# A change to a kernel

A Trainium2 kernel in raw Bass. Each change is traced through the code before it is run; then its result is given, and at the end why.

## The inputs

From the reference program:

~~~python
D_MODEL = 1024
BATCH = 1
SEQ = 512
DEPTH = 1
N_MIXERS = 2
N_ATTN_LAYERS = (DEPTH + N_MIXERS - 1) // N_MIXERS
N_FOURIER_LAYERS = DEPTH // N_MIXERS
N_DIFF_HEADS = 8
DIFF_HEAD_DIM = D_MODEL // N_DIFF_HEADS // 2
DIFF_V_DIM = 2 * DIFF_HEAD_DIM
Q_BLOCK = 128
N_FOURIER_GROUPS = 4
FOURIER_GROUP_DIM = D_MODEL // N_FOURIER_GROUPS
N_EXPERT_GROUPS = 4
EXPERTS_PER_GROUP = 4
N_EXPERTS = N_EXPERT_GROUPS * EXPERTS_PER_GROUP
EXPERT_TOP_K = 2
D_EXPERT = D_MODEL // 2
N_ADA = 6
ADA_INIT_SCALE = 0.5
EPS = 1e-6
DEPTH_2 = 2
N_ATTN_HEADS = 8
HEAD_DIM = D_MODEL // 16
ATTN_DIM = N_ATTN_HEADS * HEAD_DIM
FORGET_BIAS_MEAN = 3.0
POOL_WINDOWS = (2, 4, 8, 16)
N_POOL_GROUPS = len(POOL_WINDOWS)
POOL_GROUP_DIM = D_MODEL // 8
POOL_DIM = N_POOL_GROUPS * POOL_GROUP_DIM
EVEN_IN_DIM = 3 * ATTN_DIM + N_ATTN_HEADS + POOL_DIM
EVEN_MIX_DIM = ATTN_DIM + POOL_DIM
CONV_DIM = D_MODEL
CONV_WIDTH = 31
D_FF = 2816
FFN_CONV_WIDTH = 3
N_EVEN = (DEPTH_2 + 1) // 2
def setup_inputs(seed=0):
    out = dict(first_inputs(seed))
    for name, value in second_inputs(seed + 1).items():
        if name != "x":
            out[name + "_2"] = value
    return out
def setup_inputs(seed=0):
    import zlib
    import numpy as np
    out = dict(_drawn_inputs(seed))
    spreads = {}
    factors = {'norm_mix': 5.969,
     'norm_ffn': 4.306,
     'attn_lam_q1': 200.0,
     'attn_lam_k1': 53.16,
     'attn_lam_q2': 8.0,
     'attn_lam_k2': 8.0,
     'attn_subln': 6.316,
     'router_group_b': 8.0,
     'router_expert_b': 8.0,
     'even_q_norm_g_2': 6.118,
     'even_k_norm_g_2': 4.964,
     'odd_dw_b_2': 3.254,
     'odd_ln_b_2': 6.627,
     'ffn_conv_b_2': 3.172}
    for name, (base, spread) in spreads.items():
        noise = np.random.default_rng([zlib.crc32(name.encode()), seed]).standard_normal(out[name].shape)
        drawn = base * np.exp(spread * noise) if base else spread * noise
        out[name] = __import__('jax').numpy.asarray(drawn.astype(out[name].dtype))
    for name, factor in factors.items():
        out[name] = (out[name] * factor).astype(out[name].dtype)
    return out
~~~

## The kernel

This version passes the check below. Parts that the changes do not touch are left out, as marked.

~~~python
from contextlib import ExitStack
import concourse.bass as bass
from concourse import mybir
F32 = mybir.dt.float32
F32R = mybir.dt.float32r
I32 = mybir.dt.int32
U32 = mybir.dt.uint32
ALU = mybir.AluOpType
ACT = mybir.ActivationFunctionType
AX = mybir.AxisListType
P = 128
T = 512
NT = T // P
D = 1024
KC = D // P
H = 8
DH = 64
NE = 16
# ... lines 19 to 28 left out
PARTS_M = 6
AHEAD_M = 4
FIELDS = 5
# ... lines 32 to 37 stand in the diff
A_GROUPS = 32 // SLOTS
STREAM_B = 180
POOL_TAPS = 9
# ... lines 41 to 46 left out
LAST_TAPS = TAPS - SHIFTS * LAST_SETS
# ... lines 48 to 76 left out
class Stream:
# ... lines 78 to 80 left out
        self.before = before
# ... lines 82 to 84 left out
    def load(self, sp, i, c, src_i=None):
# ... lines 86 to 90 left out
    def split_hi(self, act, i, c):
# ... lines 92 to 94 left out
        act.activation(self.hi[:, s, :], self.raw[:, s, :], ACT.Copy).then_inc(self.hi_done, 1)
    def split_lo(self, dve, i, c):
        s = c % SLOTS
        dve.wait_ge(self.hi_done, i * SLOTS + (c + 1))
        dve.tensor_tensor(self.lo[:, s, :], self.raw[:, s, :], self.hi[:, s, :].bitcast(F32),
                          ALU.subtract).then_inc(self.lo_done, 1)
# ... lines 101 to 107 left out
class ExpertStream:
# ... lines 109 to 118 left out
    def split_hi(self, act, base, lap, c):
        loaded, before = self.loaded[c % RING]
        act.wait_ge(loaded, lap * 16 + (before + 16 * (c // RING + 1)))
        act.wait_ge(self.used, base + (c + 1))
        act.activation(self.hi[c % PARTS_M], self.ring[:, c % RING], ACT.Copy).then_inc(self.hi_done, 1)
    def split_lo(self, dve, base, c):
        dve.wait_ge(self.hi_done, base + (c + 1))
        dve.tensor_tensor(self.lo[c % PARTS_M], self.ring[:, c % RING], self.hi[c % PARTS_M].bitcast(F32),
                          ALU.subtract).then_inc(self.lo_done, 1)
# ... lines 128 to 133 left out
def build(nc, a, out):
    ctx = ExitStack()
    with ctx:
        def sb(name, shape, dt=F32, stack=ctx):
            return stack.enter_context(nc.sbuf_tensor(name, shape, dt))
# ... lines 139 to 143 left out
        with ExitStack() as st:
            h_hi = sb("h_hi", [P, KC, T], F32R, stack=st)
            h_lo = sb("h_lo", [P, KC, T], F32R, stack=st)
            raw = sb("raw", [P, SLOTS, 1024], stack=st)
# ... lines 148 to 154 stand in the diff
        scale2 = sb("scale2", [P, KC])
        gain_e = sb("gain_e", [P, KC])
        scrap = sb("scrap", [P, 2])
        at_p = tmp
# ... lines 159 to 164 left out
        src_e = sb("src_e", [P, 2], U32)
        dst_e = sb("dst_e", [P, 2], U32)
# ... lines 167 to 213 left out
        with ExitStack() as st:
            gv_hi = sb("gv_hi", [P, FC, T], F32R, stack=st)
            gv_lo = sb("gv_lo", [P, FC, T], F32R, stack=st)
        with ExitStack() as st:
            with ExitStack() as st2:
                act_out = sb("act_out", [P, KC, T], stack=st2)
# ... lines 220 to 226 left out
            shifted = sb("shifted", [P, 2, GROUPS, SHIFTS * (LAST_SETS - 1) + T], stack=st)
            glu = sb("glu", [P, 2, TAPS - 1 + T], stack=st)
# ... lines 229 to 239 stand in the diff
            rms_t = e_x0[:, 0:4 * P].rearrange("p (n c) -> p n c", n=4)
            gain_sq = e_x0[:, 4 * P:4 * P + 32 * KC].rearrange("p (k c) -> p k c", k=KC)
# ... lines 242 to 247 left out
            e_y0 = sb("e_y0", [P, D], stack=st)
            m_hi = sb("m_hi", [P, PARTS_M - SLOTS, 1024], F32R, stack=st)
            m_lo = sb("m_lo", [P, PARTS_M - SLOTS, 1024], F32R, stack=st)
            e_x = [e_x0, sb("e_x1", [P, D], stack=st)]
            e_y = [e_y0, sb("e_y1", [P, D], stack=st)]
            onehot = sb("onehot", [P, 2, NT, P], F32R, stack=st)
# ... lines 254 to 259 left out
            numbers = sb("numbers", [P, 2, 2, NT], stack=st)
            slot_table = sb("slot_table", [P, NE, FIELDS], stack=st)
# ... lines 262 to 270 stand in the diff
            wr_part = e_y0[:, 0:KC * (NG + NE)].rearrange("p (k n) -> p k n", k=KC)
# ... lines 272 to 278 stand in the diff
        def o_bank(h):
            return SSQ if h < 5 or h == H - 1 else h - 5
# ... lines 281 to 293 left out
        LAM_AT = T - 2
        STEPS = NT * H
# ... lines 296 to 302 stand in the diff
        def PR(name, i=0, w=None):
            s = PARAM[name]
            return param[:, s] if w is None else param[:, s.start + i:s.start + i + w]
        def PR_at(name, i, per=1, off=0):
            s = PARAM[name]
            at = i * per + (s.start + off)
            return param[:, at:at + 1] if isinstance(i, int) else param[:, bass.ds(at, 1)]
# ... lines 310 to 317 left out
        sm = ExpertStream(sem, a["w_m"], ring, [w_hi[:, s] for s in range(SLOTS)] + [m_hi[:, s] for s in range(PARTS_M - SLOTS)],
# ... lines 319 to 328 left out
        lam_step, lam_mm, lam_e = sems("lam_step lam_mm lam_e")
# ... lines 330 to 333 left out
        h_turned, h_tok_done, shift_done, h_stored, router_mm = sems("h_turned h_tok_done shift_done h_stored router_mm")
        wr_step, bias_mm, gain_diag_done, shift_in, std_split = sems("wr_step bias_mm gain_diag_done shift_in std_split")
        route, route_sel, route_exp, rounds_done = sems("route route_sel route_exp rounds_done")
        onehot_done, slots_done, slot_idx, iota_done, idx_ready = sems("onehot_done slots_done slot_idx iota_done idx_ready")
        first_turned, first_hi, first_lo = lam_mm, bias_mm, wr_step
        e_turned, e_hi_done, e_lo_done = sems("e_turned e_hi_done e_lo_done")
        silu_done, hid_done, hid_turned, hid_hi_done, hid_lo_done = sems(
# ... lines 341 to 346 stand in the diff
        wf_hi_done, f_mm, f_copied = lam_e, v_mm, cond_done
        wf_done = sem("wf_done")
# ... lines 349 to 351 left out
        c_stored, c_spread = in_c, y_loaded
# ... lines 353 to 370 left out
        def _(sp):
# ... lines 372 to 399 left out
            sp.dma_start(s_dram.rearrange("o (p k) -> p (o k)", k=KC), mod[:, 3 * KC:4 * KC]).then_inc(shift_in, 16)
            sp.wait_ge(shift_in, 16)
            sp.dma_start(shift_read[:], s_dram.broadcast_to([P, D])).then_inc(shift_in, 16)
            def store_tokens(t):
                sp.wait_ge(h_tok_done, t + 1)
# ... lines 405 to 410 stand in the diff
                sm.load(sp, 0, 0, c)
            store_tokens(2)
# ... lines 413 to 416 left out
            n_rounds = sp.value_load(rounds[0:1, 0:1], min_val=1, max_val=NT)
            with sp.Fori(1, n_rounds * NE) as n:
                e = n & (NE - 1)
# ... lines 420 to 429 stand in the diff
                    sp.dma_start(y_tok[:, choice, t], y_dram[row:row + P]).then_inc(y_loaded[t], 16)
            for c in range(SLOTS):
# ... lines 432 to 435 left out
            def spread_neg_c(h):
                if h >= 4:
                    sp.wait_ge(g_free, 2 * NT * (h // 2 - 1))
                sp.dma_start(nck[:, h % 4], c_dram[h:h + 1].broadcast_to([P, T])).then_inc(c_spread[h % 4], 16)
# ... lines 440 to 478 left out
        def _(act):
            norm = [0]
            def rms_square(n, j, k, ready=None, src=x, sem=x_new):
# ... lines 482 to 486 left out
                act.activation(tmp[:, j % 4], src[:, k], ACT.Square).then_inc(sq_done, 1)
# ... lines 488 to 513 left out
            def hi_parts(at, bias=None, after={}):
                for k in range(KC):
                    act.wait_ge(t_done, at + k + 1)
                    if bias is None:
                        ins = act.activation(h_hi[:, k], tmp[:, k % 4], ACT.Copy)
                    else:
                        ins = act.activation(h_hi[:, k], tmp[:, k % 4], ACT.Identity, bias=bias(k))
# ... lines 521 to 634 left out
            for t in range(NT):
                act.activation(std_of[:, t], std, ACT.Copy, scale=C("pick", t * P, 1)).then_inc(std_split, 1)
            act.activation(scrap[:, 1:2], ones[:, 0:1], ACT.Exp)
            act.wait_ge(rstd_done, 2)
            for t in range(NT):
                act.wait_ge(h_turned, t + 1)
                act.activation(h_tok[:, t].rearrange("p (b c) -> p b c", b=2), ps[:, turned_at(t):turned_at(t) + 2], ACT.Copy,
                               scale=r_tok[:, t:t + 1]).then_inc(h_tok_done, 1)
                if t < 2:
                    act.wait_ge(route_sel, t + 1)
                    act.activation((r44[:, 1], r4[:, 9])[t], (r44[:, 0], r4[:, 8])[t], ACT.Exp).then_inc(route_exp, 1)
            act.sem_inc(silu_done, 1)
            act.sem_inc(y_evicted, 1)
            act.wait_ge(rounds_done, 1)
            n_rounds = act.value_load(rounds[0:1, 0:1], min_val=1, max_val=NT)
            def expert_tokens_hi(n):
                act.wait_ge(e_turned, n + 3)
                act.activation(e_hi[:].rearrange("p (b k) c -> p b (k c)", b=2), ps[:, 0:2], ACT.Copy).then_inc(e_hi_done, 1)
# ... lines 653 to 656 left out
            def hidden_hi(n):
                act.wait_ge(hid_turned, n + 2)
                act.activation(hid_hi[:].rearrange("p f c -> p (f c)"), ps[:, 4], ACT.Copy).then_inc(hid_hi_done, 1)
            def evict_y(base, c, n, s):
                sm.multiplied(act, base, c)
                act.wait_ge(y_free, n + 1)
                act.activation(e_y[s][:].rearrange("p (b c) -> p b c", b=2), ps[:, 5:7], ACT.Copy).then_inc(y_evicted, 1)
# ... lines 664 to 677 left out
            with act.Fori(0, n_rounds) as r:
                base, lap = r * (12 * NE), r * NE
                for c in range(AHEAD_M):
                    sm.split_hi(act, base, lap, c)
                    if c == 1:
                        act.wait_ge(first_turned, r + 2)
                        act.activation(e_hi[:, 0:KC // 2].rearrange("p k c -> p (k c)"), ps[:, 0], ACT.Copy).then_inc(first_hi, 1)
                act.wait_ge(e_turned, r * NE + 3)
                act.activation(e_hi[:, KC // 2:].rearrange("p k c -> p (k c)"), ps[:, 1], ACT.Copy).then_inc(e_hi_done, 1)
# ... lines 687 to 692 left out
                    expert_act(r, m * 2 + 1, 1)
                    expert_act(r, m * 2 + 2, 0)
# ... lines 695 to 700 stand in the diff
            act.wait_ge(rms_step, 2)
            act.activation(std, rms_t[:, 0], ACT.Sqrt, bias=C("eps2"), scale=1.0 / D).then_inc(std_done, 1)
            act.activation(rms_t[:, 1], ps[:, SSQ, 0:P], ACT.Sqrt, bias=C("eps"), scale=1.0 / D).then_inc(std_done, 1)
            act.sem_inc(sq_done, KC)
            act.wait_ge(w2_in, 32)
            act.activation(wf_hi[:], w_f[:], ACT.Copy).then_inc(wf_hi_done, 1)
# ... lines 707 to 711 left out
            act.activation(negc[0:H], ps[0:H, 4], ACT.Copy).then_inc(f_copied, 1)
            sb_.multiplied(act, 0, SLOTS - 1)
            for t in range(NT):
                act.activation(v2[:, t], ps[:, t], ACT.Copy).then_inc(v2_done, 1)
# ... lines 716 to 722 left out
            def ln_qk(i, key):
                act.wait_ge(b_ms, 2 * i + key + 1)
                bank = SSQ if i else 2 + key
                act.activation(sq2[:, key], ps[:, bank], ACT.Ln, bias=C("eps")).then_inc(b_ln, 1)
# ... lines 727 to 729 left out
            def evict_u(i):
                sb_.multiplied(act, 0, U2 + 3 * i)
                act.activation(u2[:, i, 16:], ps[:, 1], ACT.Copy).then_inc(u2_done, 1)
            def pooled_hi(g):
                act.wait_ge(pool_mm, g + 1)
                act.activation(a_hi[:, NG + g], ps[:, SSQ], ACT.Copy, scale=PR("pool_scale", g, 1)).then_inc(hhi_done, 1)
            def first_neg_c():
                act.wait_ge(g_ck, 1)
                act.activation(nck[:, 0], ps[:, 0], ACT.Copy).then_inc(g_nck, 1)
# ... lines 739 to 750 left out
            def g_out_hi(both):
                i, q = both // NT, both % NT
                act.wait_ge(g_o, both + 1)
                act.activation(a_hi[:, i, q * P:(q + 1) * P], ps[:, RB, 0:P], ACT.Copy).then_inc(g_hi, 1)
# ... lines 755 to 879 left out
        def _(pe):
# ... lines 881 to 896 left out
            def spread(rows, bank):
                for t in range(NT):
                    last = pe.matmul(ps[:, bank, t * P:(t + 1) * P], C("pick", t * P, P), rows, start=True, stop=True,
                                     skip_group_check=True)
# ... lines 901 to 935 left out
            def product_t(dst, w, k, t, first, last):
                hi, lo = w
                tok = slice(t * P, (t + 1) * P)
# ... lines 939 to 1030 left out
            pe.matmul(ps[:, RB, LAM_AT:LAM_AT + 2], ones[0:DH, :], lam_prod[0:DH, :], start=True, stop=True,
                      skip_group_check=True).then_inc(lam_mm, 1)
# ... lines 1033 to 1122 left out
            def slots_of(made):
                pe.wait_ge(onehot_done, made)
                for b in range(2 * NT):
                    last = pe.matmul(ps[:, SSQ, 0:NE * FIELDS], onehot[:, b // NT, b % NT],
                                     tok_table[:, b].rearrange("p e f -> p (e f)"), start=(b == 0), stop=(b == 2 * NT - 1),
                                     skip_group_check=True)
# ... lines 1129 to 1166 left out
            def expert_down(base, c0, n):
                pe.wait_ge(hid_lo_done, n + 2)
                pe.wait_ge(y_evicted, n + 1)
# ... lines 1170 to 1189 left out
            pe.sem_inc(sm.used, PARTS_M)
            pe.sem_inc(e_turned, 2)
            pe.sem_inc(hid_turned, 1)
            pe.wait_ge(rounds_done, 1)
            n_rounds = pe.value_load(rounds[0:1, 0:1], min_val=1, max_val=NT)
# ... lines 1195 to 1211 left out
                expert_down(r * (12 * NE), 12 * NE - 4, r * NE + (NE - 1))
                slots_of(r * 3 + 6)
# ... lines 1214 to 1224 stand in the diff
                pe.wait_ge(sq_done, 2 * KC + j + 1)
                sum_of(tmp[:, j % 4], 0, j == 0, j == KC - 1)
                sum_of(tmp[:, j % 4], P, False, j == KC - 1, gain_sq[:, k])
# ... lines 1228 to 1315 left out
            def g_scores(both):
# ... lines 1317 to 1327 left out
                for j in range(2):
                    pe.matmul(ps[:, 2 * j, q * P:(q + 1) * P], C("ident"), C("causal"), start=False, stop=True,
                              skip_group_check=True).then_inc(g_s, 1)
# ... lines 1331 to 1476 left out
            def taps(it, p, last=False):
# ... lines 1478 to 1483 left out
                for n in range(sets):
                    for g in range(GROUPS):
                        done = pe.matmul(ps[32 * g:32 * (g + 1), 4 + p], blocks[:, at + (g * sets + n)],
                                         shifted[:, p, g, SHIFTS * n:SHIFTS * n + T], start=(n == 0), stop=(n == sets - 1),
                                         skip_group_check=True, tile_position=(0, 32 * g))
# ... lines 1489 to 1516 left out
        def _(dve):
# ... lines 1518 to 1524 left out
            def normalise(h_at, gain, bias=None, after={}):
# ... lines 1526 to 1528 left out
                def lo(k):
                    dve.wait_ge(hhi_done, h_at + k + 1)
                    if bias is None:
                        ins = dve.tensor_tensor(h_lo[:, k], tmp[:, k % 4], h_hi[:, k].bitcast(F32), ALU.subtract)
                    else:
                        ins = dve.scalar_tensor_tensor(out=h_lo[:, k], in0=tmp[:, k % 4], scalar=bias(k),
# ... lines 1535 to 1554 left out
            def late_column(n):
                dve.wait_ge(in_late[n % SLOTS], 16 * (n // SLOTS + 1))
                column(ada_late[:, n % SLOTS], 2 * KC + n).then_inc(late_done, 1)
# ... lines 1558 to 1587 left out
            dve.wait_ge(lam_step, 5)
# ... lines 1589 to 1625 left out
            def scale_o(h):
                oh = o[:, :, h * P:(h + 1) * P]
                dve.wait_ge(o_copied, NT * (h + 1))
                dve.tensor_tensor(oh, oh, o_r[:, :, h].unsqueeze(2).broadcast_to([P, NT, P]), ALU.mult).then_inc(o_scaled, 1)
            def o_lo(h):
                dve.wait_ge(hhi_done, KC + h + 1)
                dve.scalar_tensor_tensor(out=h_lo[:, h], in0=ps[:, o_bank(h)], scalar=subln[:, 0:1],
                                         in1=h_hi[:, h].bitcast(F32), op0=ALU.mult, op1=ALU.subtract)\
# ... lines 1634 to 1637 left out
            for g in range(STEPS):
# ... lines 1639 to 1642 left out
                if g > CARRY:
                    o_lo(g - CARRY - 1)
                if g < CARRY:
# ... lines 1646 to 1652 stand in the diff
                if g in (22, 23, 24, 25, 26):
                    scale_o(g - 22)
# ... lines 1655 to 1665 left out
            dve.tensor_tensor(wr_part, w_r[:], mod[:, 3 * KC:4 * KC].unsqueeze(2).broadcast_to([P, KC, NG + NE]), ALU.mult)\
               .then_inc(wr_step, 1)
            dve.wait_ge(wr_step, 1)
            dve.tensor_reduce(out=wr_sum, in_=wr_part.rearrange("p k n -> p n k"), axis=AX.X, op=ALU.add).then_inc(wr_step, 1)
            for m in range(KC):
                c = m + AHEAD
                if SLOTS <= c < 2 * SLOTS:
# ... lines 1673 to 1679 stand in the diff
                if m == 2:
                    dve.wait_ge(late_done, 3 * KC)
                    dve.scalar_tensor_tensor(out=scale2[:], in0=mod[:, 4 * KC:5 * KC], scalar=1.0, in1=PR("norm_ffn"),
                                             op0=ALU.add, op1=ALU.mult).then_inc(mod_done, 1)
                    dve.wait_ge(mod_done, KC + 1)
                    dve.tensor_tensor(w_r[:], w_r[:], scale2[:].unsqueeze(2).broadcast_to([P, KC, NG + NE]), ALU.mult)\
# ... lines 1686 to 1689 left out
            dve.sem_inc(sm.lo_done, RING)
            dve.sem_inc(t_done, KC)
            steps = [0]
            def link(ins):
                steps[0] += 1
                ins.then_inc(route, 1)
                dve.wait_ge(route, steps[0])
            def over(ap, axis, shape):
                return ap.unsqueeze(axis).broadcast_to(shape)
            T4, G4 = [P, NT, 4], [P, NT, NG, 4]
            pri = over(C("pri"), 1, T4)
            def first_max(values, top, key, key_max, onehot_out):
                link(dve.tensor_reduce(out=top, in_=values, axis=AX.X, op=ALU.max))
                link(dve.tensor_tensor(key, values, over(top, 2, T4), ALU.is_equal))
                link(dve.tensor_tensor(key, key, pri, ALU.mult))
                link(dve.tensor_reduce(out=key_max, in_=key, axis=AX.X, op=ALU.max))
                link(dve.tensor_tensor(onehot_out, key, over(key_max, 2, T4), ALU.is_equal))
            TN, TE = [P, NT, NG + NE], [P, NT, NE]
            chosen = r16[:, 1:3].rearrange("p n t e -> p (n t) e")
            def fields(at):
                return tok_table[:, :, :, at:at + 2].rearrange("p b e f -> p f b e")
            def for_both(values):
                return values.unsqueeze(3).broadcast_to([P, 2, 2 * NT, NE])
            chosen_twice = chosen.unsqueeze(1).broadcast_to([P, 2, 2 * NT, NE])
# ... lines 1714 to 1719 stand in the diff
            dve.wait_ge(rstd_done, 2)
            dve.wait_ge(router_mm, 1)
            link(dve.tensor_tensor(lg[:], ps[:, RB, 0:NT * (NG + NE)].rearrange("p (t n) -> p t n", t=NT), over(r_tok, 2, TN),
                                   ALU.mult))
            link(dve.tensor_tensor(lg[:], lg[:], over(router_c, 1, TN), ALU.add))
            group, choice1, choice2 = r44[:, 3], r44[:, 6], r44[:, 7]
            first_max(lg[:, :, 0:NG], r4[:, 0], r44[:, 2], r4[:, 1], group)
            dve.tensor_tensor(r44[:, 0], lg[:, :, 0:NG], over(r4[:, 0], 2, T4), ALU.subtract).then_inc(route_sel, 1)
            link(dve.tensor_tensor(r16[:, 0].rearrange("p t (g e) -> p t g e", g=NG),
                                   lg[:, :, NG:].rearrange("p t (g e) -> p t g e", g=NG), over(group, 3, G4), ALU.mult))
            link(dve.tensor_reduce(out=r44[:, 4], in_=r16[:, 0].rearrange("p t (g e) -> p t e g", g=NG), axis=AX.X,
                                   op=ALU.add))
            first_max(r44[:, 4], r4[:, 4], r44[:, 2], r4[:, 5], choice1)
            link(dve.scalar_tensor_tensor(out=r44[:, 5], in0=choice1, scalar=-BIG, in1=r44[:, 4], op0=ALU.mult, op1=ALU.add))
            first_max(r44[:, 5], r4[:, 6], r44[:, 2], r4[:, 7], choice2)
            dve.tensor_tensor(r4[:, 8], r4[:, 6], r4[:, 4], ALU.subtract).then_inc(route_sel, 1)
# ... lines 1736 to 1738 left out
            dve.tensor_tensor(r16[:, 0], r16[:, 1], r16[:, 2], ALU.add).then_inc(route_sel, 1)
# ... lines 1740 to 1754 left out
            link(dve.tensor_reduce(out=pos[:].rearrange("p n t -> p (n t)"), in_=pos_of[:].rearrange("p n t e -> p (n t) e"),
                                   axis=AX.X, op=ALU.add))
            link(dve.tensor_tensor(pos_first, pos_of[:, 0, :, 0], pos_of[:, 1, :, 0], ALU.add))
            def slots_wanted():
                for n in range(2):
                    dve.tensor_tensor(onehot[:, n], over(pos[:, n], 2, [P, NT, P]), over(iota_r[:], 1, [P, NT, P]),
                                      ALU.is_equal).then_inc(onehot_done, 1)
            def first_wanted():
                dve.tensor_tensor(first_of[:], over(pos_first, 2, [P, NT, P]), over(iota_r[:], 1, [P, NT, P]),
                                  ALU.is_equal).then_inc(onehot_done, 1)
# ... lines 1765 to 1778 left out
            def hidden_lo(n):
                dve.wait_ge(hid_hi_done, n + 1)
                dve.tensor_tensor(hid_lo[:].rearrange("p f c -> p (f c)"), ps[:, 4],
                                  hid_hi[:].bitcast(F32).rearrange("p f c -> p (f c)"), ALU.subtract).then_inc(hid_lo_done, 1)
# ... lines 1783 to 1802 left out
            dve.sem_inc(hid_done, 1)
            dve.sem_inc(hid_lo_done, 1)
            dve.sem_inc(e_lo_done, 1)
            dve.wait_ge(rounds_done, 1)
            n_rounds = dve.value_load(rounds[0:1, 0:1], min_val=1, max_val=NT)
# ... lines 1808 to 1814 stand in the diff
                                         in1=slot_table[:, :, 0:2].rearrange("p e f -> p f e"), op0=ALU.mult, op1=ALU.add)\
                   .then_inc(slot_idx, 1)
                dve.wait_ge(slot_idx, r * 3 + 2)
                dve.tensor_scalar(slot_rows[:], slot_rows_f[:], 4096.0, None, ALU.add).then_inc(slot_idx, 1)
# ... lines 1819 to 1822 left out
                dve.tensor_tensor(e_lo[:, 0:KC // 2].rearrange("p k c -> p (k c)"), ps[:, 0],
                                  e_hi[:, 0:KC // 2].bitcast(F32).rearrange("p k c -> p (k c)"), ALU.subtract).then_inc(first_lo, 1)
                sm.split_lo(dve, base, 2)
                dve.wait_ge(e_hi_done, r * NE + 1)
                dve.tensor_tensor(e_lo[:, KC // 2:].rearrange("p k c -> p (k c)"), ps[:, 1],
                                  e_hi[:, KC // 2:].bitcast(F32).rearrange("p k c -> p (k c)"), ALU.subtract).then_inc(e_lo_done, 1)
# ... lines 1829 to 1837 left out
                dve.tensor_scalar(iota_r[:], iota_r[:], float(P), None, ALU.add).then_inc(iota_done, 1)
                dve.wait_ge(iota_done, r + 2)
                first_wanted()
                slots_wanted()
# ... lines 1842 to 1852 stand in the diff
                                         in1=x[:, k], op0=ALU.mult, op1=ALU.add).then_inc(x_new, 1)
            sb_.split_lo(dve, 0, 0)
            dve.tensor_tensor(gain_e[:], PR("norm_final"), PR("even_norm"), ALU.mult)
            dve.wait_ge(sq_free, 4 + KC * 4)
            dve.tensor_scalar(rms_t[:, 3], ps[:, SSQ, 0:P], C("eps"), None, ALU.mult).then_inc(rms_step, 1)
# ... lines 1858 to 1864 left out
            dve.tensor_tensor(wf_lo[:], w_f[:], wf_hi[:].bitcast(F32), ALU.subtract).then_inc(wf_done, 1)
# ... lines 1866 to 1868 left out
            dve.tensor_scalar(gain_q[:], PR("q_norm"), DH ** -0.5, None, ALU.mult).then_inc(f_step, 1)
            dve.wait_ge(rb_done, 4)
            for k in range(KC):
                dve.scalar_tensor_tensor(out=x[:, k], in0=x[:, k], scalar=PR("norm_final", k, 1), in1=ps[:, RB - 1],
                                         op0=ALU.mult, op1=ALU.mult).then_inc(x_new, 1)
                if k == KC // 2:
                    sb_.split_lo(dve, 0, Q2 + 1)
            dve.tensor_copy(sel[0:H, 0], const[0:H, CONST["ident"].start:CONST["ident"].start + 1].broadcast_to([H, P]))\
# ... lines 1877 to 1880 left out
            dve.tensor_tensor(fl[:, 0].rearrange("p (t h) -> p t h", t=NT),
                              ps[:, RB, 0:NT * H].rearrange("p (t h) -> p t h", t=NT),
                              over(PR("b_f"), 1, [P, NT, H]), ALU.add).then_inc(mix_step, 1)
# ... lines 1884 to 1889 left out
            dve.scalar_tensor_tensor(out=fl[:, 4], in0=fl[:, 0], scalar=0.0, in1=fl[:, 3], op0=ALU.min,
                                     op1=ALU.subtract).then_inc(f_step, 1)
# ... lines 1892 to 1897 left out
            def normed_qk(i, key):
                bank = 5 if key else 3 if i else SSQ
                gain = PR("k_norm") if key else gain_q[:, 0:1]
# ... lines 1901 to 1903 left out
            def mix(g):
                w = win[:, g]
                dve.wait_ge(win_step, (g + 1) * (g + 2) // 2)
                dve.tensor_tensor(fix16[:, g % 2], w[:, 16:32], C("invcount", 16 * g, 16), ALU.mult).then_inc(mix_step, 1)
                dve.scalar_tensor_tensor(out=w[:, 32:], in0=w[:, 32:], scalar=1.0 / WIN[g],
                                         in1=u2[:, g, 32:], op0=ALU.mult, op1=ALU.subtract).then_inc(mix_step, 1)
# ... lines 1910 to 1941 left out
            def g_out_lo(both):
                i, cols = both // NT, slice(both % NT * P, (both % NT + 1) * P)
# ... lines 1944 to 2083 left out
            def last_taps():
# ... lines 2085 to 2087 left out
                for n in range(LAST_TAPS):
                    j = TAPS - LAST_TAPS + n
                    src, w, acc = glu[:, p, j:j + T], PR("dw_w", q * TAPS + j, 1), fresh[n % 2]
                    if n >= 2:
                        dve.wait_ge(dve_tap, before + n - 1)
                        ins = dve.scalar_tensor_tensor(out=conv[:, q] if n == LAST_TAPS - 1 else acc, in0=src, scalar=w, in1=acc,
                                                       op0=ALU.mult, op1=ALU.add)
                    elif n:
                        ins = dve.tensor_scalar(acc, src, w, None, ALU.mult)
                    else:
                        ins = dve.tensor_scalar(acc, src, w, PR("dw_b", q, 1), ALU.mult, ALU.add)
                    ins.then_inc(dve_tap, 1)
# ... lines 2100 to 2130 left out
            for k in range(KC):
                dve.tensor_tensor(conv[:, k], conv[:, k], ps[:, RB], ALU.subtract).then_inc(centred, 1)
# ... lines 2133 to 2135 left out
            for k in range(KC + 2):
# ... lines 2137 to 2141 left out
                if k >= 2:
                    dve.wait_ge(hhi_done, 5 * KC + NG + k - 1)
                    dve.tensor_tensor(c_lo[:, k - 2], act_out[:, k - 2], c_hi[:, k - 2].bitcast(F32), ALU.subtract)\
# ... lines 2145 to 2148 left out
        def _(pool):
            def settle(slot):
                return pool.tensor_tensor(pool_carrier[:, slot:slot + 1], C("one"), C("one"), ALU.mult)
            def add_squares(n):
                total = squares_of(n)
                for j in range(1, SUMMED):
                    pool.wait_ge(sq_done, KC * n + j + 1)
                    if j > 1:
# ... lines 2157 to 2170 stand in the diff
                pool.wait_ge(e_turned, r * NE + e + 1)
                settle(0)
                pool.tensor_copy(src_e[:, s:s + 1], column(slot_src, e)).then_inc(idx_ready, 1)
                pool.wait_ge(idx_ready, copied)
                settle(1)
                if isinstance(e, int) and e == 1:
                    pool.wait_ge(h_stored, 16 * NT)
                pool.indirect_dma_start(e_x[s][:], None, h_dram, bass.IndirectOffsetOnAxis(ap=src_e[:, s:s + 1], axis=0),
                                        bounds_check=T - 1, oob_is_err=False).then_inc(fetched[s], 16)
            def scatter(r, e, s, copied):
                pool.tensor_copy(dst_e[:, s:s + 1], column(slot_dst, e)).then_inc(idx_ready, 1)
                pool.wait_ge(idx_ready, copied)
                pool.wait_ge(y_evicted, r * NE + e + 2)
# ... lines 2184 to 2197 stand in the diff
                    gather(r, m * 2 + 5, 1, done + m * 4 + 7)
                    scattered_to(r, m * 2)
                    scatter(r, m * 2 + 1, 1, done + m * 4 + 8)
                    gather(r, m * 2 + 6, 0, done + m * 4 + 9)
# ... lines 2202 to 2222 stand in the diff
                pool.tensor_tensor(dst[:, 2 * w - 1:], src[:, 2 * w - 1:], src[:, w - 1:16 + T - w], ALU.add)\
                   .then_inc(win_step, 1)
# ... lines 2225 to 2229 left out
            settle(0)
            pool.sem_inc(part_done, 2)
            pool.sem_inc(part_step, 4)
            pool.wait_ge(taps_in, 32 + 16)
            settle(2)
            n = GROUPS * PE_SETS * (KC - 2)
            for at, many in ((0, n), (n, GROUPS * (NEXT_SETS + LAST_SETS))):
                shape = [P, many, 32]
                pool.tensor_tensor(blocks[:, at:at + many], taps_w[:, 0:32].unsqueeze(1).broadcast_to(shape),
                                   taps_w[:, 32 + at:32 + at + many].unsqueeze(2).broadcast_to(shape), ALU.mult).then_inc(blocks_done, 1)
            def summed(it, p):
# ... lines 2241 to 2246 left out
                settle(p).then_inc(part_done, 1)
# ... lines 2248 to 2362 left out
~~~

## The check

Each version is built for the chip and then run in the instruction-level simulator with its race detector on. The run must end, and the outputs must be finite and agree with the reference within bounds. A version can fail by a data race, a semaphore race, a deadlock, NaN or inf, wrong values, a read of memory that it has not written, or a refusal by the build. The simulator fills memory that was never written with NaN and refuses most reads of bytes that still belong to an earlier tile.

## Change 1, to the kernel above

~~~diff
--- before.py
+++ after.py
@@ -32,6 +32,9 @@
 PHASE = 56
 MEAN = 6
 SUMMED = KC - 2
+LATE = 2
+COPIES = 2 * NE - LATE
+FAR = 8192.0
 EPS = 1e-6
 BIG = 1e30
 LAST_FIRST = [KC - 1, KC - 2] + list(range(KC - 2))
@@ -148,7 +151,15 @@
         ring = sb("ring", [P, RING, 1024])
         w_hi = sb("w_hi", [P, SLOTS, 1024], F32R)
         w_lo = sb("w_lo", [P, SLOTS, 1024], F32R)
-        tmp = sb("tmp", [P, 4, T])
+        with ExitStack() as st:
+            tmp = sb("tmp", [P, 4, T], stack=st)
+        with ExitStack() as st:
+            sb("first_of_at", [P, T], stack=st)
+            first_of = sb("first_of", [P, NT, P], F32R, stack=st)
+            tok_table = sb("tok_table", [P, 2 * NT, NE, FIELDS], F32R, stack=st)
+            pos_of = sb("pos_of", [P, 2, NT, NE], stack=st)
+            pos_first = sb("pos_first", [P, P], stack=st)[:, 0:NT]
+        sb("tmp_at", [P, 4, T])
         ones = sb("ones", [P, P])
         mod = sb("mod", [P, 6 * KC])
         scale1 = sb("scale1", [P, KC])
@@ -229,11 +240,7 @@
             taps_w = sb("taps_w", [P, 32 + GROUPS * (PE_SETS * (KC - 2) + NEXT_SETS + LAST_SETS)], stack=st)
         with ExitStack() as st:
             with ExitStack() as st2:
-                tok_table = sb("tok_table", [P, 2 * NT, NE, FIELDS], F32R, stack=st2)
-                pos_of = sb("pos_of", [P, 2, NT, NE], stack=st2)
-                first_of = sb("first_of", [P, NT, P], F32R, stack=st2)
-                pos_first = sb("pos_first", [P, P], stack=st2)[:, 0:NT]
-                sb("h_tok_at", [P, KC * T - 2 * NT * NE * (FIELDS + 1) - T - P], stack=st2)
+                sb("h_tok_at", [P, KC * T], stack=st2)
                 h_tok = sb("h_tok", [P, NT, D], stack=st2)
             y_tok = sb("y_tok", [P, 2, NT, D], stack=st)
             e_x0 = sb("e_x0", [P, D], stack=st)
@@ -262,9 +269,13 @@
             slot_gate = sb("slot_gate", [P, NE], stack=st)
             slot_rows_f = sb("slot_rows_f", [P, 2, NE], stack=st)
             slot_rows = sb("slot_rows", [P, 2, NE], U32, stack=st)
+            slot_late = sb("slot_late", [P, LATE * NT], stack=st)
+            dst_late = sb("dst_late", [P, LATE], U32, stack=st)
             slot_src, slot_dst = slot_rows[:, 0], slot_rows[:, 1]
             shift_read, shift_rows = e_x[1], e_y[1]
             std_of = tmp[:, 0].rearrange("p (t c) -> p t c", t=NT)
+            token_at = slot_late[:, 0:LATE * NT].rearrange("p (e t) -> p e t", e=LATE)
+            late_hi, late_lo = m_hi, m_lo
             router_c = e_y0[:, 10 * (NG + NE):11 * (NG + NE)]
             r_tok = e_y0[:, 12 * (NG + NE):12 * (NG + NE) + NT]
             gain_diag = [(e_silu, e_hid)[k // 4][:, k % 4 * P:(k % 4 + 1) * P] for k in range(KC)]
@@ -272,7 +283,7 @@
             wr_sum = e_y0[:, KC * (NG + NE):(KC + 1) * (NG + NE)]
         h_dram = nc.dram_tensor("h_dram", (T, D), F32, kind="Internal").ap()
         s_dram = nc.dram_tensor("s_dram", (1, D), F32, kind="Internal").ap()
-        y_dram = nc.dram_tensor("y_dram", (2 * T, D), F32, kind="Internal").ap()
+        y_dram = nc.dram_tensor("y_dram", (2 * T + LATE, D), F32, kind="Internal").ap()
         c_dram = nc.dram_tensor("c_dram", (H, T), F32, kind="Internal").ap()
         ps = ctx.enter_context(nc.psum_tensor("ps", [P, 8, T], F32))
         SSQ, RB = 7, 6
@@ -296,7 +307,7 @@
         CARRY = STEPS - 6
         V_MM = 2 * NT - 1
         EARLY = CONST["pick"].stop
-        LATE_STEPS = 20
+        LAM_STEPSS = 20
         def C(name, i=0, w=None):
             s = CONST[name]
             return const[:, s] if w is None else const[:, s.start + i:s.start + i + w]
@@ -341,6 +352,7 @@
             "silu_done hid_done hid_turned hid_hi_done hid_lo_done")
         y_evicted, scattered, y_free, y_added, y_turned = sems("y_evicted scattered y_free y_added y_turned")
         y_loaded = in_ada
+        y_zeroed, late_step, late_hi_done, late_lo_done = shift_in, lam_step, std_split, route_sel
         out_sem = sem("out_sem")
         w2_in, b_sq, b_ms, b_ln, b_rt, qk_new = sems("w2_in b_sq b_ms b_ln b_rt qk_new")
         v2_done, zeroed, u2_done = sems("v2_done zeroed u2_done")
@@ -405,6 +417,9 @@
                 sp.dma_start(h_dram[t * P:(t + 1) * P], h_tok[:, t]).then_inc(h_stored, 16)
             for c in range(8):
                 sm.load(sp, 0, 0, c)
+            sp.wait_ge(zeroed, 1)
+            sp.dma_start(y_dram[0:2 * T].rearrange("(p n) d -> p n d", p=P), e_x[0][:].unsqueeze(1).broadcast_to([P, 2 * NT, D]))\
+                .then_inc(y_zeroed, 16)
             store_tokens(0)
             store_tokens(1)
             for c in (8, 9):
@@ -420,10 +435,7 @@
                 sp.lower_val(e)
                 for c in range(RING):
                     sm.load(sp, n * 12, e, c)
-            slots_end = n_rounds + 1
-            sp.lower_val(slots_end)
-            sp.wait_ge(y_free, n_rounds * NE + 2)
-            sp.wait_ge(slots_done, slots_end)
+            sp.wait_ge(y_free, n_rounds * NE)
             for t in range(NT):
                 for choice in range(2):
                     row = choice * T + t * P
@@ -695,6 +707,9 @@
                 expert_act(r, NE - 1, 1)
                 hidden_hi(r * NE + (NE - 1))
                 evict_y(base, 12 * NE - 1, r * NE + (NE - 1), 1)
+            act.wait_ge(y_evicted, n_rounds * NE + 1)
+            for j in range(LATE):
+                act.activation(late_hi[:, j], e_y[j][:], ACT.Copy).then_inc(late_hi_done, 1)
             sqrt_table()
             sb_.split_hi(act, 0, 0)
             squares_of_both(KC)
@@ -1214,11 +1229,19 @@
             pe.wait_ge(sm.used, n_rounds * (12 * NE) + PARTS_M)
             pe.sem_inc(sb_.used, SLOTS)
             pe.wait_ge(y_evicted, n_rounds * NE + 1)
-            for t in range(NT):
-                pe.wait_ge(y_added, t + 1)
+            pe.wait_ge(y_added, NT)
+            for k in LAST_FIRST:
+                for t in range(NT):
+                    pe.matmul(ps[:, k, t * P:(t + 1) * P], y_tok[:, 0, t, k * P:(k + 1) * P], C("ident"), start=(t == 0),
+                              stop=False, is_transpose=True, skip_group_check=True)
+            for j in range(LATE):
+                pe.wait_ge(late_lo_done, 3 + LATE + j + 1)
                 for k in LAST_FIRST:
-                    ins = pe.transpose(ps[:, k, t * P:(t + 1) * P], y_tok[:, 0, t, k * P:(k + 1) * P], C("ident"))
-                    if t == NT - 1:
+                    cols = slice(k * P, (k + 1) * P)
+                    pe.matmul(ps[:, k], late_hi[:, j, cols], onehot[:, j].rearrange("p t c -> p (t c)"), start=False, stop=False, skip_group_check=True)
+                    ins = pe.matmul(ps[:, k], late_lo[:, j, cols], onehot[:, j].rearrange("p t c -> p (t c)"), start=False, stop=(j == LATE - 1),
+                                    skip_group_check=True)
+                    if j == LATE - 1:
                         ins.then_inc(y_turned, 1)
             pe.wait_ge(x_new, KC + 2)
             for j, k in enumerate(LAST_FIRST):
@@ -1646,7 +1669,7 @@
                     biased(g + 2)
                 if g <= CARRY + 3 and g % 2:
                     sa.split_lo(dve, 0, KC + 3 + g // 2 + AHEAD)
-                if g < LATE_STEPS and g % 2 == 0:
+                if g < LAM_STEPSS and g % 2 == 0:
                     late_column(6 + g // 2)
                 if g == 21:
                     roots_of_o(0, 5, 1)
@@ -1673,7 +1696,7 @@
                     sa.split_lo(dve, 6, c)
                 for n in range(3 if m < 2 else 2):
                     if m < 7:
-                        late_column(6 + LATE_STEPS // 2 + n + (3 * m if m < 2 else 2 * m + 2))
+                        late_column(6 + LAM_STEPSS // 2 + n + (3 * m if m < 2 else 2 * m + 2))
                 if m == 3:
                     dve.wait_ge(bias_mm, 1)
                     dve.tensor_tensor(router_c, ps[:, 0, 0:NG + NE], PR("router_b"), ALU.add).then_inc(wr_step, 1)
@@ -1714,6 +1737,8 @@
             for n in range(3):
                 link(dve.tensor_copy(numbers[:, n // 2, n % 2], C("tok")))
             link(dve.tensor_scalar(numbers[:, 1, 1], C("tok"), float(T), None, ALU.add))
+            for j in range(LATE):
+                link(dve.tensor_scalar(dst_late[:, j:j + 1], C("tok")[:, 0:1], FAR, float(2 * T + j), ALU.mult, ALU.add))
             dve.tensor_scalar(iota_r[:], C("iota"), 1.0, None, ALU.add).then_inc(iota_done, 1)
             dve.wait_ge(rb_done, 2)
             dve.reciprocal(r_tok, ps[:, SSQ, R_AT:R_AT + NT]).then_inc(rstd_done, 1)
@@ -1808,7 +1833,7 @@
             with dve.Fori(0, n_rounds) as r:
                 base = r * (12 * NE)
                 dve.wait_ge(slots_done, r + 1)
-                dve.wait_ge(idx_ready, r * (2 * NE - 1) + 1)
+                dve.wait_ge(idx_ready, r * COPIES + 1)
                 dve.tensor_copy(slot_table[:].rearrange("p e f -> p (e f)"), ps[:, SSQ, 0:NE * FIELDS]).then_inc(slot_idx, 1)
                 dve.wait_ge(slot_idx, r * 3 + 1)
                 dve.scalar_tensor_tensor(out=slot_rows_f[:], in0=over(slot_table[:, :, 2], 1, [P, 2, NE]), scalar=-4096.0,
@@ -1842,11 +1867,21 @@
             dve.wait_ge(sm.lo_done, n_rounds * (12 * NE) + RING)
             dve.sem_inc(sb_.lo_done, SLOTS)
             for t in range(NT):
-                dve.wait_ge(y_loaded[t], 16 + 32)
-                dve.tensor_tensor(y_tok[:, 0, t], y_tok[:, 0, t], y_tok[:, 1, t], ALU.add).then_inc(y_added, 1)
-                if t == 0:
-                    gain = over(PR("norm_final"), 2, [P, KC, 32])
-                    dve.tensor_tensor(gain_sq, gain, gain, ALU.mult)
+                dve.tensor_scalar(token_at[:, :, t], slot_rows_f[:, 0, NE - LATE:NE], 4096.0 - t * P, None, ALU.add)\
+                    .then_inc(late_step, 1)
+            dve.wait_ge(y_loaded[NT - 1], 16 + 32)
+            dve.wait_ge(y_added, NT - 1)
+            dve.tensor_tensor(y_tok[:, 0, NT - 1], y_tok[:, 0, NT - 1], y_tok[:, 1, NT - 1], ALU.add).then_inc(y_added, 1)
+            dve.wait_ge(late_step, 5 + NT)
+            dve.wait_ge(slots_done, n_rounds + 1)
+            for j in range(LATE):
+                dve.tensor_tensor(onehot[:, j], over(token_at[:, j], 2, [P, NT, P]), over(C("iota"), 1, [P, NT, P]),
+                                  ALU.is_equal).then_inc(late_lo_done, 1)
+            for j in range(LATE):
+                dve.wait_ge(late_hi_done, NT + j + 1)
+                dve.tensor_tensor(late_lo[:, j], e_y[j][:], late_hi[:, j].bitcast(F32), ALU.subtract).then_inc(late_lo_done, 1)
+            gain = over(PR("norm_final"), 2, [P, KC, 32])
+            dve.tensor_tensor(gain_sq, gain, gain, ALU.mult)
             for n, k in enumerate(LAST_FIRST):
                 dve.wait_ge(y_turned, n + 1)
                 dve.scalar_tensor_tensor(out=x[:, k], in0=ps[:, k], scalar=mod[:, 5 * KC + k:5 * KC + k + 1],
@@ -2157,14 +2192,16 @@
                         pool.wait_ge(sq_free, 4 + KC * n + j)
                     pool.tensor_tensor(total, tmp[:, 0] if j == 1 else total, tmp[:, j % 4], ALU.add).then_inc(sq_free, 2 if j == 1 else 1)
             pool.sem_inc(idx_ready, 1)
-            pool.sem_inc(y_free, 2)
             pool.wait_ge(x_new, 1)
             pool.memset(e_x[0][:], 0.0).then_inc(zeroed, 1)
             pool.wait_ge(shift_done, 1)
             pool.memset(e_x[1][:], 0.0).then_inc(zeroed, 1)
             pool.wait_ge(rounds_done, 1)
             n_rounds = pool.value_load(rounds[0:1, 0:1], min_val=1, max_val=NT)
-            pool.wait_ge(zeroed, 2)
+            pool.wait_ge(h_tok_done, NT)
+            pool.memset(e_y[0][:], 0.0).then_inc(zeroed, 1)
+            pool.wait_ge(zeroed, 3)
+            pool.wait_ge(y_zeroed, 32 + 16)
             def column(ap, e):
                 return ap[:, e:e + 1] if isinstance(e, int) else ap[:, bass.ds(e, 1)]
             def gather(r, e, s, copied):
@@ -2184,14 +2221,25 @@
                 settle(3)
                 pool.indirect_dma_start(y_dram, bass.IndirectOffsetOnAxis(ap=dst_e[:, s:s + 1], axis=0), e_y[s][:], None,
                                         bounds_check=2 * T - 1, oob_is_err=False).then_inc(scattered, 16)
+            def scatter_late(r):
+                pool.wait_ge(idx_ready, r * COPIES + 1)
+                pool.wait_ge(y_evicted, r * NE + 1)
+                settle(3)
+                for j in range(LATE):
+                    pool.indirect_dma_start(y_dram, bass.IndirectOffsetOnAxis(ap=dst_late[:, j:j + 1], axis=0), e_y[j][:], None,
+                                            bounds_check=2 * T + LATE - 1, oob_is_err=False).then_inc(scattered, 16)
+                pool.wait_ge(scattered, r * (16 * NE) + 16 * LATE)
+                settle(2).then_inc(y_free, LATE)
             def scattered_to(r, e):
-                pool.wait_ge(scattered, r * (16 * NE) + e * 16 + 16)
+                pool.wait_ge(scattered, r * (16 * NE) + e * 16 + (16 * LATE + 16))
                 settle(2).then_inc(y_free, 1)
             with pool.Fori(0, n_rounds) as r:
                 pool.wait_ge(slot_idx, r * 3 + 3)
-                done = r * (2 * NE - 1)
-                for e in range(1, 4):
-                    gather(r, e, e % 2, done + (e + 1))
+                done = r * COPIES
+                gather(r, 1, 1, done + 2)
+                gather(r, 2, 0, done + 3)
+                scatter_late(r)
+                gather(r, 3, 1, done + 4)
                 gather(r, 4, 0, done + 5)
                 scatter(r, 0, 0, done + 6)
                 with pool.Fori(0, NE // 2 - 3) as m:
@@ -2202,21 +2250,25 @@
                     scattered_to(r, m * 2 + 1)
                     scatter(r, m * 2 + 2, 0, done + m * 4 + 10)
                 gather(r, NE - 1, 1, done + (2 * NE - 5))
-                for e in range(NE - 5, NE):
+                for e in range(NE - 5, NE - LATE):
                     scattered_to(r, e - 1)
                     scatter(r, e, e % 2, done + (2 * NE - 4 + e - (NE - 5)))
-                scattered_to(r, NE - 1)
+                pool.tensor_copy(dst_late[:], slot_dst[:, NE - LATE:NE]).then_inc(idx_ready, 1)
+                scattered_to(r, NE - LATE - 1)
             pool.wait_ge(scattered, n_rounds * (16 * NE))
+            for t in range(NT - 1):
+                pool.wait_ge(y_loaded[t], 16 + 32)
+                pool.tensor_tensor(y_tok[:, 0, t], y_tok[:, 0, t], y_tok[:, 1, t], ALU.add).then_inc(y_added, 1)
             pool.wait_ge(y_turned, KC)
             settle(0)
             pool.memset(u2[:, :, 0:16], 0.0).then_inc(zeroed, 1)
-            pool.wait_ge(zeroed, 3)
+            pool.wait_ge(zeroed, 4)
             def window(g, d):
                 n, w = g * (g + 1) // 2 + d, 2 ** d
                 src = u2[:, g] if d == 0 else win[:, g] if (g - d) % 2 else win_tmp[:]
                 dst = win_tmp[:] if (g - d) % 2 else win[:, g]
                 if d == 0:
-                    pool.wait_ge(zeroed, 3)
+                    pool.wait_ge(zeroed, 4)
                     pool.wait_ge(u2_done, g + 1)
                 else:
                     pool.wait_ge(win_step, n)
~~~

### Trace

1. The diff in order.
   - Constants LATE=2, COPIES=2*16-2=30, FAR=8192.
   - `tmp` (8 KiB) gets an overlay: `first_of`, `tok_table`, `pos_of`, `pos_first`. `h_tok_at` becomes plain padding.
   - New `slot_late`, `dst_late`, `token_at`; `late_hi`/`late_lo` alias `m_hi`/`m_lo`.
   - `y_dram` gains 2 rows.
   - LATE_STEPS is renamed LAM_STEPSS.
   - Semaphores `shift_in`, `lam_step`, `std_split`, `route_sel` are reused.
   - SP zero-fills `y_dram` and waits on `y_free` only.
   - ACT copies `e_y` into `late_hi`.
   - PE does accumulating transposes, then one-hot matmuls.
   - DVE builds `dst_late`, the one-hots and the low parts, and moves `gain_sq`.
   - Pool zeroes `e_y[0]`, uses `scatter_late`, has new counts and three of the adds.

2. Overlay size. first_of_at 512 + first_of 512 + tok_table 8*16*5=640 + pos_of 128 + pos_first 128 = 1920 words, against 2048 in `tmp`. `sb("tmp_at")` keeps the range. `tmp[:, 0]`, which holds `std_of`, stays clear of the named tensors. The old padding was 4096-768-512-128 plus four tensors, so `h_tok` and `y_tok` keep their places.

3. Does anyone use `tmp[:, 1:4]` while the tables live? Before: squares of the second norm are read by PE. DVE waits `rb_done` 2 and `rstd_done` 2 before routing, and the table contents depend on the routing chain. After: `act.activation(tmp[:, j % 4], ..., ACT.Square)` for the final norm needs the new x, hence `y_turned`, which PE gives after its last `slots_of`. The Trainium skill, in "TensorE: Matmul & The Clock Gate", says matmuls complete in program order, so PE's reads of `tok_table` and `first_of` are over. DVE's own table accesses also precede the x update. Lines 1740-1754 and the square waits are left out; nothing printed conflicts.

4. `idx_ready` counts. Start 1. Lap r with done=30r: gathers 1, 2, 3, 4 reach +2..+5; scatter 0 +6. Loop m=0: gather 5 +7, scatter 1 +8, gather 6 +9, scatter 2 +10. m=4: scatter 10 at +26. Gather 15 is +27; scatters 11, 12, 13 are +28, +29, +30. The `dst_late` copy makes +31 = 30(r+1)+1. That is what `scatter_late` and DVE await next lap, so `slot_rows` is not overwritten early.

5. `scattered` and `y_free`. Each lap has 2 late scatters plus experts 0..13: 16 DMAs, 256 counts. `scattered_to(r, 0)` awaits 256r+48, exactly two late ones plus one; e=13 awaits 256r+256. `y_free` gains 2 and then 14, so 16. Eviction n=0 needs 1, n=1 needs 2, n=2 needs 3 (scatter 0 done), n=15 needs 16 (scatter 13 done). Both late scatters are in flight together, but the wait is for their full sum. No index or source is rewritten before it.

6. Deadlock question: `scatter_late(r)` awaits `y_evicted` 16r+1, meaning all evictions of the previous lap. The last needs `y_free` 16r, already given by `scattered_to(13)`. Gathers 1 and 2 wait on `e_turned` 16r+2 and 16r+3; the latter is expert 0 being turned, which needs no new `y_free` from this lap. SP's `zeroed` wait needs only `x_new` 1. No cycle in printed lines.

7. First lap: `dst_late[:, j]` = p*8192+1024+j. Partition 0 hits the spare row 1024+j; the others exceed 1025 and are skipped. The source `e_y[0]` is zeroed after `rounds_done` and `h_tok_done` NT, so `router_c` and `r_tok` are dead. `e_y[1]` is `shift_rows`, whose readers and this DMA only read. Later laps hold true rows or 4096, which is out of bounds.

8. Zero fill. `"(p n) d -> p n d"` gives n=8, matching the broadcast `[P, 8, D]`. The source is zeroed (`zeroed` 1). Pool awaits `y_zeroed` 48 before gathering into `e_x[0]` or scattering, and 48 is the sum of all three DMAs on `shift_in`. That closes the data race.

9. Can the new +16 on `shift_in` satisfy the old consumer's wait for 32 while the `shift_read` DMA is in flight? "DMA: Bandwidth & Descriptors" warns exactly about two flying DMAs on one semaphore. SP waits `shift_in` 16, starts the second DMA, issues eight loads, waits `zeroed` 1, and starts the third. `zeroed` 1 follows `x_new` 1, not `shift_done`. The consumer of 32 is in lines left out. Shift columns are n=8..15, done by g=18 of the attention steps. Whether the consumer's wait precedes `x_new` 1 or the loads' waits is not printed. This remains an open risk rather than a shown failure.

10. Final combination. SP awaits `y_free` 16*n_rounds, which covers every issued scatter. The dropped `slots_done` wait guarded tables under `y_tok`; they have moved to `tmp`. The stores from `h_tok` beneath `y_tok` are covered by `h_stored`. Pool adds t=0..2 after `y_loaded` 48, DVE waits `y_added` 3 then adds t=3, and PE waits 4.

11. Late values. `slot_rows_f` holds token-4096 for a filled slot and 0 otherwise; adding 4096-128t gives the token's column in its block, or about 4096, which matches nothing. Expert 14 is in `e_y[0]` and 15 in `e_y[1]`, matching j. `late_step` goes 5 to 9 and DVE awaits 9. `late_lo_done` goes 3 to 5 for one-hots, then 6 and 7; PE awaits 6 and 7. `std_split` goes 4 to 6. `onehot` is rewritten after `slots_done` n_rounds+1. `m_hi` has 6-SLOTS slots; SLOTS is not printed, but the index set fits two. ACT writes it after its last eviction, behind PE's last product.

12. PSUM. For each bank, t=0 has start=True and the next three start=False. "PSUM — Partial Sum Buffer" says fp32 transposes set the written bits, and a write on cleared bits overwrites. So the blocks at t=1..3 overwrite, and the F32R matmuls then add over all 512 columns. `y_evicted` 16n+1 frees banks 5 and 6. Banks 0..7 are otherwise as before.

13. `gain_sq` lies in `e_x0`; it is written after the expert work is over and before DVE's `x_new`, so PE sees it. `zeroed` now reaches 4, and both printed waits moved from 3 to 4. Growth in SBUF is a few bytes per partition.

14. Forecast: all printed counts, overlays and bounds close. The riskiest new accesses are the tables under `tmp`, closed by the routing chain before and by `y_turned` after. The one residual doubt is the shared `shift_in`, a possible semaphore race whose deciding line is left out. A pass is more likely than not.

Verdict before the run: it passes the check (chance of passing: 62 in 100).

### Result

The version passed the check. It also gave the right result on a Trainium2 chip.

## Why change 1 passed

A near version failed with a data race:

~~~text
RaceCondition: Single-core race (core 0)
WRITE(e_y0) without proper synchronization with prior op READ(e_y0) which is Activation instruction #253, but this WRITE is only synchronized with Activation instructions through #252.
Prior Instruction I-1190 : ACT Activation wait:S[h_turned]>=3 out=[dt.float32@h_tok_set+2048:[[4096, 128], [1, 1024]]] in=[dt.float32@ps_set+2048:[[4096, 128], [1, 1024]], 0, dt.float32@e_y0_set+242:[[1024, 128], [1, 1]], 0] func=ActivationFunctionType.Copy  update:S[h_tok_done]++1
Current Instruction I-11334 :  PL Memset out=[dt.float32@e_y0_set:[[1024, 128], [1, 1024]]] mode=Const constant=0  update:S[zeroed]++1
~~~

From that version to this one:

~~~diff
--- before.py
+++ after.py
@@ -2199,4 +2199,5 @@
             pool.wait_ge(rounds_done, 1)
             n_rounds = pool.value_load(rounds[0:1, 0:1], min_val=1, max_val=NT)
+            pool.wait_ge(h_tok_done, NT)
             pool.memset(e_y[0][:], 0.0).then_inc(zeroed, 1)
             pool.wait_ge(zeroed, 3)
~~~

The tightest place is the new `pool.memset(e_y[0][:], 0.0)`. It clears all 1024 columns of `e_y0`, and `r_tok` lies there at `12 * (NG + NE)`, columns 240 to 243. ACT reads `r_tok[:, t:t + 1]` as the scale of each `h_tok` copy and then increments `h_tok_done`. The added `pool.wait_ge(h_tok_done, NT)` makes all four copies complete before the memset.

The near version lacks only that line. Its message names the pair. I-1190 waits `S[h_turned]>=3` and reads `e_y0_set+242`, the copy for t=2; I-11334 is the memset. `rounds_done` alone does not cover it. ACT issues the copies for t=0 and t=1, each followed by an `ACT.Exp` that increments `route_exp`, and the copies for t=2 and t=3 come after those. Routing likely needs those exponentials, so `rounds_done` orders the memset only up to the second one. That fits "only synchronized with Activation instructions through #252", with the t=2 copy as #253. The t=3 copy would be equally open, though the message stops at the first.

The deciding rule, that a wait on one producer covers only what precedes its increment, comes from the code and the message. No chip run of the near version is shown; by the code, a memset that lands before the t=2 or t=3 copy would scale that block's tokens by zero.

The trace in hindsight. The forecast was right. Step 7 decided it: it puts the memset after `h_tok_done` NT and calls `r_tok` dead, though it does not say that `rounds_done` alone would fail. Recounted: 30 `idx_ready` per lap plus 1, 256 `scattered` per lap, 2 + 14 `y_free`, `late_lo_done` 6 and 7, `late_step` 9, `zeroed` 4. Step 9 left open the shared `shift_in`, whose consumer is not printed; the simulator's pass settles that for the checker. Step 3 rests partly on left-out square waits and routing lines, and step 11 on an unprinted SLOTS.

To carry over. When a change adds a full-buffer clear, list every small view carved from that buffer and check that the clear waits on the last reader of each, not merely on a result computed from an earlier instruction of that reader's engine.
